# A change to a kernel

A Trainium2 kernel in Tile. Each change is traced through the code before it is run; then its result is given, and at the end why.

## The inputs

From the reference program:

~~~python
D_MODEL = 1024
BATCH = 1
SEQ = 256
DEPTH = 2
CHUNK = 64
N_A = DEPTH // 2
N_B = DEPTH - N_A
RET_HEADS = 4
RET_QK_DIM = D_MODEL // RET_HEADS
RET_V_DIM = 2 * D_MODEL // RET_HEADS
ROPE_BASE = 10000.0
FOX_HEADS = 16
FOX_HEAD_DIM = D_MODEL // FOX_HEADS
Q_BLOCK = 128
FORGET_BIAS = 3.0
D_FF = 2816
N_EXPERTS = 8
TOP_K = 2
D_FF_EXPERT = 3584
N_DENSE = (DEPTH + 1) // 2
N_MOE = DEPTH // 2
EPS = 1e-6
kernel_name = "yoco_retention_fox_moe_trunk"
_drawn_inputs = setup_inputs
def setup_inputs(seed: int = 0) -> dict:
    key = jax.random.key(seed)
    ks = jax.random.split(key, 32)
    D = D_MODEL
    f32 = jnp.float32
    def nrm(k, shape):
        return jax.random.normal(k, shape, f32)
    def w(k, shape, fan_in, scale=1.0):
        return nrm(k, shape) * (scale * fan_in ** -0.5)
    return {
        "x": nrm(ks[0], (BATCH, SEQ, D)),
        "c": nrm(ks[1], (BATCH, D)),
        "ada_w": w(ks[2], (DEPTH, D, 6 * D), D, 0.5),
        "ada_b": 0.02 * nrm(ks[3], (DEPTH, 6 * D)),
        "norm_g": 1.0 + 0.01 * nrm(ks[4], (DEPTH, 2, D)),
        "ret_w_in": w(ks[5], (N_A, D, 6 * D), D),
        "ret_w_o": w(ks[6], (N_A, 2 * D, D), 2 * D),
        "kv_ada_w": w(ks[7], (D, 2 * D), D, 0.5),
        "kv_ada_b": 0.02 * nrm(ks[8], (2 * D,)),
        "kv_norm_g": 1.0 + 0.01 * nrm(ks[9], (D,)),
        "fox_w_kv": w(ks[10], (D, 2 * D), D),
        "fox_w_f": w(ks[11], (D, FOX_HEADS), D),
        "fox_b_f": FORGET_BIAS + 0.1 * nrm(ks[12], (FOX_HEADS,)),
        "fox_w_qg": w(ks[13], (N_B, D, 2 * D), D),
        "fox_w_o": w(ks[14], (N_B, D, D), D),
        "ffn_w_gate": w(ks[15], (N_DENSE, D, D_FF), D),
        "ffn_w_up": w(ks[16], (N_DENSE, D, D_FF), D),
        "ffn_w_down": w(ks[17], (N_DENSE, D_FF, D), D_FF),
        "router_w": w(ks[18], (N_MOE, D, N_EXPERTS), D),
        "router_b": 0.01 * nrm(ks[19], (N_MOE, N_EXPERTS)),
        "moe_w_gate": w(ks[20], (N_MOE, N_EXPERTS, D, D_FF_EXPERT), D),
        "moe_w_up": w(ks[21], (N_MOE, N_EXPERTS, D, D_FF_EXPERT), D),
        "moe_w_down": w(ks[22], (N_MOE, N_EXPERTS, D_FF_EXPERT, D), D_FF_EXPERT),
        "final_ada_w": w(ks[23], (D, 2 * D), D, 0.5),
        "final_ada_b": 0.02 * nrm(ks[24], (2 * D,)),
        "final_norm_g": 1.0 + 0.01 * nrm(ks[25], (D,)),
    }
def setup_inputs(seed=0):
    import zlib
    import numpy as np
    out = dict(_drawn_inputs(seed))
    spreads = {}
    factors = {'norm_g': 4.051,
     'kv_ada_b': 7.619,
     'kv_norm_g': 8.0,
     'fox_w_f': 3.667,
     'fox_b_f': 8.0,
     'router_b': 4.41,
     'final_norm_g': 34.59,
     'final_ada_b': 2.995}
    for name, (base, spread) in spreads.items():
        noise = np.random.default_rng([zlib.crc32(name.encode()), seed]).standard_normal(out[name].shape)
        drawn = base * np.exp(spread * noise) if base else spread * noise
        out[name] = __import__('jax').numpy.asarray(drawn.astype(out[name].dtype))
    for name, factor in factors.items():
        out[name] = (out[name] * factor).astype(out[name].dtype)
    return out
~~~

## The kernel

This version passes the check below. Parts that the changes do not touch are left out, as marked.

~~~python
from contextlib import ExitStack
from functools import partial
import numpy as np
import concourse.bass as bass
import concourse.tile as tile
from concourse import mybir
from concourse._compat import with_exitstack
F32 = mybir.dt.float32
F32R = mybir.dt.float32r
I32 = mybir.dt.int32
AF = mybir.ActivationFunctionType
OP = mybir.AluOpType
AX = mybir.AxisListType
PSUM = bass.MemoryType.PSUM
D, S, KT, TT = 1024, 256, 8, 2
EPS = 1e-6
RH, CHUNK = 4, 64
FH = 16
DFF, NE, DFE = 2816, 8, 3584
NEG = -1e30
def constants():
    f = np.float32
    half = 128
# ... lines 24 to 41 left out
def trunk(ctx: ExitStack, tc: tile.TileContext, x, c, ada_w, ada_b, norm_g, ret_w_in, ret_w_o,
# ... lines 43 to 46 left out
    mm, vec, act = nc.tensor.matmul, nc.vector, nc.scalar
    def pool(name, bufs=1, **kw):
        return tc.tile_pool(name=name, bufs=bufs, reuse_waits="tile", **kw)
    keep = ctx.enter_context(pool("keep"))
    ps = ctx.enter_context(pool("ps", space=PSUM))
    wp = ctx.enter_context(pool("wp"))
    BANKS = {"mm": 4, "at": 4}
    def bank(shape, name="pm", tag="mm"):
        return ps.tile(shape, F32, tag=tag, bufs=BANKS[tag], name=name)
    def row_bcast(src, offset, n):
        return bass.AP(tensor=src.tensor, offset=src.offset + offset, ap=[[0, 128], [1, n]])
    def rearr(src, offset, pitch, kt, n):
        return bass.AP(tensor=src.tensor, offset=src.offset + offset,
                       ap=[[pitch, 128], [128 * pitch, kt], [1, n]])
    class Ring:
        def __init__(self, tag, dtype, n):
            self.tag, self.dtype, self.n = tag, dtype, 0
            self.base, self.more, self.phase = [(wp, n)], [], None
        def extend(self, p, n, phase):
            self.more, self.phase, self.n = [(p, n)], phase, 0
        def size(self, phase):
            return sum(k for _, k in self.slots(phase))
        def slots(self, phase):
            return (self.more if phase is not None and phase == self.phase else []) + self.base
        def tile(self, shape, phase=None):
            slots = self.slots(phase)
            i = self.n % sum(k for _, k in slots)
            self.n += 1
            for p, k in slots:
                if i < k:
                    return p.tile(shape, self.dtype, tag=self.tag, bufs=k, name=self.tag)
                i -= k
    NR, NW = 4, 6
    rawr, hir, lor = Ring("raw", F32, NR), Ring("whi", F32R, NW), Ring("wlo", F32R, NW)
    class Stream:
        def __init__(self):
            self.items, self.loaded, self.used, self.h = [], 0, 0, 0
            self.raws, self.made, self.spare = {}, [], 2
        def load(self, upto):
            while self.loaded < min(upto, len(self.items)):
                it = self.items[self.loaded]
                raw = rawr.tile(it["shape"], it.get("phase"))
                nc.sync.dma_start(raw, it["src"])
                self.raws[self.loaded] = raw
                self.loaded += 1
        def step(self, later):
            it = self.items[self.used]
            self.load(self.used + rawr.size(it.get("phase")))
            raw = self.raws[self.used]
            if "use" in it:
                later.append(partial(it["use"], raw, self.h))
                self.h = 1 - self.h
                if self.h == 0:
                    self.done()
                return
            _, k, n = it["shape"]
            i = self.h
            if it["by"] == "n":
                part, hs = raw[:, :, i * n // 2:(i + 1) * n // 2], [128, k, n // 2]
            else:
                part, hs = raw[:, i * k // 2:(i + 1) * k // 2, :], [128, k // 2, n]
            hi = hir.tile(hs, it["phase"])
            act.copy(hi, part)
            lo = lor.tile(hs, it["phase"])
            later.append(partial(vec.tensor_tensor, lo, part, hi.bitcast(F32), op=OP.subtract))
            self.made.append((hi, lo))
            self.h = 1 - i
            if self.h == 0:
                self.done()
        def done(self):
            del self.raws[self.used]
            self.used += 1
        def fill(self, spare, steps):
            later = []
            while self.used < len(self.items) and steps > 0:
                it = self.items[self.used]
                if "use" not in it and len(self.made) >= hir.size(it["phase"]) - spare:
                    break
                self.step(later)
                steps -= 1
            return later
        def half(self, steps=3):
            while not self.made:
                self.start()
            w = self.made.pop(0)
            later = self.fill(self.spare, steps)
            tick()
            for f in later:
                f()
            return w
        def start(self):
            later = []
            self.step(later)
            for f in later:
                f()
    stream = Stream()
    side, queue = [], []
    def tick():
        for g in side[::-1]:
            if next(g, "end") == "end":
                side.remove(g)
        if queue:
            g = queue.pop(0)
            if next(g, "end") != "end":
                side.append(g)
    def flush():
        while side or queue:
            tick()
    def split(hi, lo, src):
        act.copy(hi, src)
        vec.tensor_tensor(lo, src, hi.bitcast(F32), op=OP.subtract)
    p1 = ctx.enter_context(ExitStack())
# ... lines 159 to 162 left out
    ctx.enter_context(rpool("edge")).tile([128, 120], F32, name="edge")
    xin_pool = ctx.enter_context(ExitStack())
    xp = xin_pool.enter_context(rpool("xp"))
    crow = xp.tile([8, 128], F32, name="crow")
    nc.sync.dma_start(crow, c.rearrange("b (k p) -> (b k) p", p=128))
    cm = keep.tile([128, 904], F32, name="cm")
    nc.sync.dma_start(cm[:, :256], misc[:, :256])
    ident, ones, tri, stri, iota = (cm[:, i * 128:(i + 1) * 128] for i in range(5))
    fmask, prio = cm[:, 640:896], cm[:, 896:904]
    xt = xp.tile([128, TT, D], F32, name="xt")
    nc.sync.dma_start(xt, x.rearrange("b (t p) d -> p (b t) d", p=128))
    invd = keep.tile([128, 1], F32, name="invd")
    vec.memset(invd, 1.0 / D)
    epsc = keep.tile([128, 1], F32, name="epsc")
    keep.tile([128, 24], F32, name="keeppad")
    vec.memset(epsc, EPS)
    csil = keep.tile([128, KT], F32, name="csil")
    vcol = keep.tile([128, 152], F32, name="vcol")
    ng = lambda i: vcol[:, 112 + i * 8:120 + i * 8]
    kvg = vcol[:, 144:152]
    hT = np1.tile([128, KT, S], F32, name="hT")
    wf = np1.tile([128, KT, FH], F32, name="wf")
    bf = np1.tile([128, FH], F32, name="bf")
    rw = np1.tile([128, KT, 32], F32, name="rw")
    rb_ = np1.tile([128, 1], F32, name="rb_")
    fold = np1.tile([128, NE], F32, name="fold")
    cols, rowp, early_rows = {}, [], []
    def ada_add(acc, raw, kt, kt0=0):
        if kt == kt0:
            vec.tensor_scalar(acc, raw[:, kt % 2, :], csil[:, kt:kt + 1], None, op0=OP.mult)
        else:
            vec.scalar_tensor_tensor(acc, raw[:, kt % 2, :], csil[:, kt:kt + 1], acc, op0=OP.mult, op1=OP.add)
    def ada_acc():
        return np1.tile([128, D], F32, tag="adaacc", bufs=4, name="adaacc")
    def ada_col(acc, key, bias):
        yield
        pcs = [bank([128, 4, 128], name="pc", tag="at") for _ in range(2)]
        for i in range(8):
            nc.tensor.transpose(pcs[i // 4][:, i % 4, :], acc[:, i * 128:(i + 1) * 128], ident)
        yield
        t = keep.tile([128, 8], F32, name=f"ada_{key}")
# ... lines 204 to 209 left out
    def ada_row(acc, key, off, plus, times):
        t = keep.tile([128, D], F32, name=key)
        off_t = rowp[0].tile([128, D], F32, tag="rowb", name="rowb")
# ... lines 213 to 215 left out
        for n in range(2):
            sl = slice(n * 512, (n + 1) * 512)
            pr = bank([128, 512], name="pr", tag="at")
            mm(pr, ones, acc[:, n * 512:(n + 1) * 512], start=True, stop=True)
            vec.scalar_tensor_tensor(t[:, sl], pr, plus, off_t[:, sl], op0=OP.add, op1=OP.add)
        if times is not None:
            g = rowp[0].tile([128, D], F32, tag="rowb", name="rowg")
# ... lines 223 to 228 left out
    def col_sum(m, block, v, start, stop):
        if start and m % 4 == 0:
            pcs.append(bank([128, 4], name="pc", tag="at"))
        mm(pcs[m // 4][:, m % 4:m % 4 + 1], block, v, start=start and m % 4 == 0, stop=stop, skip_group_check=True)
    def first_items(name):
        src, off, pitch, _ = ada_src(0, name)
        acc = first[name] = ada_acc()
        on_pe = (0, 2) if name == "sh1" else ()
        def use(raw, kt):
            if kt in on_pe:
                for m in range(8):
                    col_sum(m, raw[:, kt % 2, m * 128:(m + 1) * 128], csil[:, kt:kt + 1], kt == on_pe[0], False)
                return
            if name == "sc1" or kt < KT - 2:
                ada_add(acc, raw, kt, 1 if 0 in on_pe else 0)
                return
            sl = slice(kt % 2 * 512, kt % 2 * 512 + 512)
            for k in range(2):
                vec.scalar_tensor_tensor(acc[:, sl], raw[:, k, sl], csil[:, KT - 2 + k:KT - 1 + k], acc[:, sl],
                                         op0=OP.mult, op1=OP.add)
        return [dict(src=rearr(src, off + s * 256 * pitch, pitch, 2, D), shape=[128, 2, D],
                     use=lambda raw, k, s=s: use(raw, 2 * s + k)) for s in range(4)]
    ADA = ("sh1", "sc1", "g1", "sh2", "sc2", "g2")
    def ada_src(l, name):
        i = ADA.index(name)
        return ada_w, l * D * 6 * D + i * D, 6 * D, vcol[:, l * 48 + i * 8:l * 48 + i * 8 + 8]
    kept = []
    def gap():
        if kept:
            g = kept.pop(0)
            next(g)
            next(g)
            queue.append(g)
            queue.extend(kept)
            kept.clear()
    def ada_items(src, offset, pitch, finish, keep_back=False, rows=False):
        hold = {}
        def use(raw, kt):
# ... lines 267 to 270 left out
                def late():
                    yield
                    yield
                    yield from finish(hold["acc"])
# ... lines 275 to 280 left out
        return [dict(src=rearr(src, offset + s * 256 * pitch, pitch, 2, D), shape=[128, 2, D],
                     use=lambda raw, k, s=s: use(raw, 2 * s + k)) for s in range(4)]
    def ada_cols(l, name, keep_back=False):
        src, off, pitch, bias = ada_src(l, name)
        return ada_items(src, off, pitch, lambda acc: ada_col(acc, f"{name}_{l}", bias), keep_back)
    def kv_cols(i, key, keep_back=False):
        return ada_items(kv_ada_w, i * D, 2 * D,
                         lambda acc: ada_col(acc, key, vcol[:, 96 + i * 8:104 + i * 8]), keep_back)
    def rows(src, off, pitch, key, bias, plus, times):
        return ada_items(src, off, pitch, lambda acc: ada_row(acc, key, bias, plus, times), rows=True)
    def gain(key, g, name):
        t = keep.tile([128, KT], F32, name=name)
        vec.scalar_tensor_tensor(t, cols[key], 1.0, g, op0=OP.add, op1=OP.mult)
        return t
    K8, K4, K2 = ([128, KT, 256], "n"), ([128, 4, 512], "k"), ([128, 2, D], "n")
    def want(src, offset, pitch, kind, phase=None):
        shape, by = kind
        return [dict(src=rearr(src, offset, pitch, shape[1], shape[2]), shape=shape, by=by, phase=phase)]
    def want4(src, offset, pitch, phase=None):
        return sum((want(src, offset + hf * 512 * pitch, pitch, K4, phase) for hf in range(2)), [])
    def mixed(weights, others, lo, hi):
        res, done = [], 0
        for i, w in enumerate(weights):
            res.append(w)
            upto = min(len(others), max(0, -(-len(others) * (i + 1 - lo) // max(1, hi - lo))))
            res += others[done:upto]
            done = max(done, upto)
        return res + others[done:]
    NJ, EJ = DFF // 256, DFE // 512
# ... lines 310 to 328 left out
    for j in range(4):
        wx += want(fox_w_o, j * 256 * D, D, K2)
    stream.items += first_items("sc1") + first_items("sh1")
    stream.items.insert(7, wr.pop(0))
    stream.items += mixed(
        wr + wf_ + wx,
        ada_cols(0, "g1") + ada_cols(0, "sh2") + ada_cols(0, "sc2") + ada_cols(0, "g2", True)
# ... lines 336 to 341 left out
    chunks = [(e, j, min(2, EJ - j)) for e in range(NE) for j in range(0, EJ, 2)]
    for before, chunk in zip([None] + chunks, chunks + [None]):
        if chunk:
            e, j, n = chunk
            for src in (moe_w_gate, moe_w_up):
                off = e * D * DFE + j * 512
                if n == 1:
                    stream.items += want4(src, off, DFE, "moe")
                else:
                    for k in range(0, KT, 2):
                        stream.items += want(src, off + k * 128 * DFE, DFE, K2, "moe")
        if before:
            e, j, n = before
            for i in range(2 * n):
                stream.items += want(moe_w_down, (e * DFE + j * 512 + i * 256) * D, D, K2, "moe")
    def rsqrt(p, v, shape, name):
        iv = p.tile(shape, I32, name=name + "i", tag="rs_i", bufs=2)
        y = p.tile(shape, F32, name=name + "y", tag="rs_y", bufs=2)
        t = p.tile(shape, F32, name=name + "t", tag="rs_t", bufs=2)
# ... lines 361 to 363 left out
        for _ in range(3):
# ... lines 365 to 369 left out
    def newton(r, u, v):
        vec.reciprocal(r, v)
        vec.tensor_tensor(u, u, r, op=OP.mult)
        vec.tensor_tensor(u, u, r, op=OP.mult)
        vec.scalar_tensor_tensor(r, u, 1.5, r, op0=OP.add, op1=OP.mult)
    class Norm:
        def __init__(self, p):
            self.p, self.sq, self.n = p, [], 0
            self.st = bank([128, TT], name="st", tag="at")
            self.v = p.tile([128, TT], F32, name="nv")
        def square(self, kt):
            if kt == 0:
                act.activation(self.v[:, 0:1], epsc, AF.Sqrt)
            sq = self.p.tile([128, S], F32, tag="mt", bufs=8, name="sq")
            act.activation(sq, hT[:, kt, :], AF.Square)
            self.sq.append(sq)
        def sum(self, upto=KT):
            while self.n < min(upto, len(self.sq)):
                for t in range(TT):
                    mm(self.st[:, t:t + 1], self.sq[self.n][:, t * 128:(t + 1) * 128], invd,
                       start=(self.n == 0 and t == 0), stop=(self.n == KT - 1), skip_group_check=True)
                self.n += 1
        def finish(self, fillers=(gap, gap)):
            self.sum()
            fillers[0]()
            p = self.p
            v = self.v
            act.activation(v, self.st, AF.Sqrt, bias=epsc)
            r = p.tile([128, TT], F32, name="nr")
            u = p.tile([128, TT], F32, name="nu")
            vec.tensor_scalar(u, self.st, EPS, -0.5, op0=OP.add, op1=OP.mult)
            newton(r, u, v)
            dg = p.tile([128, TT, 128], F32, name="dg")
            for t in range(TT):
                vec.tensor_scalar(dg[:, t, :], ident, r[:, t:t + 1], None, op0=OP.mult)
            self.rb = bank([128, S], name="rb", tag="at")
            mm(self.rb, ones, dg.rearrange("p t k -> p (t k)"), start=True, stop=True)
            fillers[1]()
        def modulate(self, g, sh, hi, lo=None):
            ts = []
            for kt in range(KT):
                t = self.p.tile([128, S], F32, tag="mt", bufs=8, name="mt")
                ts.append(t)
                vec.scalar_tensor_tensor(t, hT[:, kt, :], g[:, kt:kt + 1], self.rb, op0=OP.mult, op1=OP.mult)
            yield
            for kt, t in enumerate(ts):
                act.activation(hi[:, kt, :], t, AF.Identity, bias=sh[:, kt:kt + 1])
            if lo is not None:
                for kt, t in enumerate(ts):
                    vec.scalar_tensor_tensor(lo[:, kt, :], t, sh[:, kt:kt + 1], hi[:, kt, :].bitcast(F32),
                                             op0=OP.add, op1=OP.subtract)
                    yield
    def run(gen):
        for _ in gen:
            pass
    PASSES = ((0, 0), (1, 0), (0, 1))
    def proj_b(dst, xs, first=False):
        if first:
            w = [stream.half(), stream.half()]
            for i, (a, b) in enumerate(PASSES):
                for kt in range(KT):
                    for j in range(2):
                        mm(dst[:, j, :], w[j][a][:, kt, :], xs[b][:, kt, :], start=(kt + i + j == 0),
                           stop=(i == 2 and kt == KT - 1), skip_group_check=True)
            return
        for j in range(2):
            w = stream.half()
            for i, (a, b) in enumerate(PASSES):
                for kt in range(KT):
                    mm(dst[:, j, :], w[a][:, kt, :], xs[b][:, kt, :],
                       start=(kt == 0 and i == 0), stop=(kt == KT - 1 and i == 2))
    def proj_a(dsts, w, xs, kt0, nk, first, last):
        for t, dst in enumerate(dsts):
            for k in range(nk):
                for i, (a, b) in enumerate(PASSES):
                    mm(dst, xs[b][:, kt0 + k, t * 128:t * 128 + 128], w[a][:, k, :],
                       start=(first and k == 0 and i == 0), stop=(last and k == nk - 1 and i == 2))
    def proj_a4(dsts, xs):
        for i in range(4):
            proj_a(dsts, stream.half(), xs, i * 2, 2, i == 0, i == 3)
    def out_acc(acc, xs, nk, first, last, gcol=None, norm=None):
        for nt in range(KT):
            if nt % 4 == 0:
                w = stream.half(0 if last else 3)
            for k in range(nk):
                for i, (a, b) in enumerate(PASSES):
                    mm(acc[nt // 2][:, nt % 2, :], w[a][:, k, nt % 4 * 128:nt % 4 * 128 + 128], xs[b][:, k, :],
                       start=(first and nt % 2 == 0 and k == 0 and i == 0),
                       stop=(last and k == nk - 1 and i == 2), skip_group_check=True)
            if last:
                if nt % 2:
                    for m in (nt - 1, nt):
                        vec.scalar_tensor_tensor(hT[:, m, :], acc[m // 2][:, m % 2, :], gcol[:, m:m + 1],
                                                 hT[:, m, :], op0=OP.mult, op1=OP.add)
                        norm.square(m)
                norm.sum(nt - 2)
    def accs():
        return [bank([128, 2, S], name=f"acc{i}") for i in range(4)]
    vrow = xp.tile([128, 2, 128], F32, name="vrow")
# ... lines 469 to 471 left out
    act.dma_start(vrow[96:112, 0, :], kv_ada_b.rearrange("(k p) -> k p", p=128))
    stream.load(NR)
    pv = bank([128, KT], tag="at")
    nc.tensor.transpose(pv, crow, ident[0:8, 0:8])
    act.activation(csil, pv, AF.Silu)
    norm = Norm(np1)
    for kt in range(0, KT, 2):
        px = bank([128, 2, S], name="px")
        for j in range(2):
            for t in range(TT):
                nc.tensor.transpose(px[:, j, t * 128:(t + 1) * 128],
                                    xt[:, t, (kt + j) * 128:(kt + j + 1) * 128], ident)
        act.copy(hT[:, kt:kt + 2, :], px)
        norm.square(kt)
        norm.square(kt + 1)
        norm.sum(kt)
    for _ in range(4):
        stream.start()
    norm.finish()
    pv = bank([128, 152], tag="at")
    nc.tensor.transpose(pv[:, 112:152], vrow[0:40, 1, :], ident[0:40, 0:40])
    nc.tensor.transpose(pv[:, 0:112], vrow[0:112, 0, :], ident[0:112, 0:112])
    act.copy(vcol, pv)
    for _ in range(5):
        stream.start()
    g = ada_col(first["sc1"], "sc1_0", vcol[:, 8:16])
    next(g)
    next(g)
    next(g)
    for _ in range(4):
        stream.start()
    run(g)
    xin_pool.close()
    with ExitStack() as st:
        rp = st.enter_context(rpool("rp"))
        ah = rp.tile([128, KT, S], F32R, name="ah")
        al = rp.tile([128, KT, S], F32R, name="al")
        sh = keep.tile([128, KT], F32, name="ada_sh1_0")
        shift = norm.modulate(gain("sc1_0", ng(0), "G00"), sh, ah, al)
        next(shift)
        stream.start()
        los = []
        stream.step(los)
# ... lines 515 to 523 left out
        rot = rp.tile([128, 2, S], F32, name="rot")
        act.dma_start(rot, rope)
        xs = (ah, al)
        zs = {}
        def rotary(name, first=False):
            pq = bank([128, 2, S], name="pq")
            proj_b(pq, xs, first)
            t1 = rp.tile([128, 2, S], F32, tag="rt1", name="rt1")
            t2 = rp.tile([128, 2, S], F32, tag="rt2", name="rt2")
            q = rp.tile([128, 2, S], F32, tag=name, bufs=2, name=name)
            vec.tensor_tensor(t1, pq, rot[:, None, 0, :].to_broadcast([128, 2, S]), op=OP.mult)
            vec.tensor_tensor(t2, pq, rot[:, None, 1, :].to_broadcast([128, 2, S]), op=OP.mult)
            vec.tensor_tensor(q[:, 0, :], t1[:, 0, :], t2[:, 1, :], op=OP.subtract)
            vec.tensor_tensor(q[:, 1, :], t1[:, 1, :], t2[:, 0, :], op=OP.add)
            return q
        def token_major(name, fn):
            dst = [bank([128, 512], name="pa") for _ in range(TT)]
            proj_a4(dst, xs)
            o = rp.tile([128, TT, 512], F32, tag=name, bufs=2, name=name)
            for t in range(TT):
                act.activation(o[:, t, :], dst[t], fn)
            return o
        def mix(h, q, k, v, sg, dec):
            pst = bank([128, 384], name="pst", tag="at")
            for d in range(2):
                mm(pst[:, 0:256], k[:, d, 0:128], q[:, d, :], start=(d == 0), stop=(d == 1))
            for d in range(2):
                mm(pst[:, 256:384], k[:, d, 128:256], q[:, d, 128:256], start=(d == 0), stop=(d == 1))
            sd = rp.tile([128, 384], F32, tag="sd", bufs=1, name="sd")
            vec.tensor_tensor(sd, pst, dec, op=OP.mult)
            yield
            yield
            po = [bank([128, 512], name="po", tag="at") for _ in range(TT)]
            mm(po[0], sd[:, 0:128], v[:, 0, :], start=True, stop=True)
            mm(po[1], sd[:, 128:256], v[:, 0, :], start=True, stop=False)
            mm(po[1], sd[:, 256:384], v[:, 1, :], start=False, stop=True)
            mv = rp.tile([128, TT, 2], F32, tag="mv", bufs=2, name="mv")
            for t in range(TT):
                bs = rp.tile([128, 6], F32, tag="bs", bufs=2, name="bs")
                vec.bn_stats(bs, po[t])
                vec.bn_aggr(mv[:, t, :], bs)
            var = rp.tile([128, TT], F32, tag="var", bufs=2, name="var")
# ... lines 566 to 574 left out
            if h == 0:
                rp.tile([128, 32], F32, name="rppad")
            zh = rp.tile([128, 4, S], F32R, tag="zh", bufs=3, name="zh")
            zl = rp.tile([128, 4, S], F32R, tag="zl", bufs=3, name="zl")
            if h == 0:
                rp.tile([128, 16], F32, name="rppad2")
            zs[h] = (zh, zl)
            for kk in range(0, 4, 2):
                pz = bank([128, 2, S], name="pz", tag="at")
                for j in range(2):
                    for t in range(TT):
                        nc.tensor.transpose(pz[:, j, t * 128:(t + 1) * 128],
                                            sg[:, t, (kk + j) * 128:(kk + j + 1) * 128], ident)
                split(zh[:, kk:kk + 2, :], zl[:, kk:kk + 2, :], pz)
                yield
        for h in range(RH):
            if h == 1:
                act.dma_start(cm[:, 256:], misc[:, 256:])
                for i in (rw, rb_):
                    vec.memset(i, 0.0)
                vec.tensor_tensor(fold, ident[:, 0:NE], ident[:, 32:32 + NE], op=OP.add)
                for i in (64, 96):
                    vec.tensor_tensor(fold, fold, ident[:, i:i + NE], op=OP.add)
                act.dma_start(wf, fox_w_f.rearrange("(k p) h -> p k h", p=128))
                act.dma_start(bf, row_bcast(fox_b_f, 0, FH))
                act.dma_start(rw[:, :, 0:NE], router_w.rearrange("l (k p) e -> p (l k) e", p=128))
                act.dma_start(rb_[0:NE, :], router_b.rearrange("l e -> e l"))
            dec = rp.tile([128, 384], F32, tag="dec", bufs=2, name="dec")
            act.dma_start(dec, decay[:, h, :])
            q, k = rotary("qT", h == 0), rotary("kT")
            v, sg = token_major("v", AF.Copy), token_major("sg", AF.Silu)
            queue.append(mix(h, q, k, v, sg, dec))
        acc = accs()
        for h in range(RH):
            for kk in range(0, 4, 2):
                last = h == RH - 1 and kk == 2
                if last:
                    flush()
                    norm = Norm(np1)
                zh, zl = zs[h]
                out_acc(acc, (zh[:, kk:kk + 2, :], zl[:, kk:kk + 2, :]), 2, h == 0 and kk == 0, last,
                        cols.get("g1_0"), norm)
        norm.finish()
    with ExitStack() as st:
        fp = st.enter_context(rpool("fp"))
        mh = fp.tile([128, KT, S], F32R, name="mh")
        ml = fp.tile([128, KT, S], F32R, name="ml")
        run(norm.modulate(gain("sc2_0", ng(1), "G01"), cols["sh2_0"], mh, ml))
        xs = (mh, ml)
        acc = accs()
        hid = []
        for j in range(NJ + 1):
            if j < NJ:
                pg = bank([128, 2, S], name="pg", tag="at")
                proj_b(pg, xs, j == 0)
                hd = fp.tile([128, 2, S], F32, tag="hd", bufs=2, name="hd")
                act.activation(hd, pg, AF.Silu)
                pu = bank([128, 2, S], name="pu", tag="at")
                proj_b(pu, xs)
                vec.tensor_tensor(hd, pu, hd, op=OP.mult)
                hh = fp.tile([128, 2, S], F32R, tag="hh", bufs=2, name="hh")
                hl = fp.tile([128, 2, S], F32R, tag="hl", bufs=2, name="hl")
                if j == 0:
                    fp.tile([128, 16], F32, name="fppad")
                split(hh, hl, hd)
                hid.append((hh, hl))
            if j:
                last = j == NJ
                if last:
                    flush()
                    norm = Norm(np1)
                out_acc(acc, hid[j - 1], 2, j == 1, last, cols.get("g2_0"), norm)
        norm.finish()
    with ExitStack() as st:
        xp2 = st.enter_context(rpool("xp2"))
        S3 = [128, TT, FH]
        Ft = xp2.tile([128, TT, 80], F32, name="Ft")
        nsel = xp2.tile([80, FH], F32R, name="nsel")
        fz, fa, fe, fu, fl, fr = (xp2.tile(S3, F32, name=n) for n in ("fz", "fa", "fe", "fu", "fl", "fr"))
        mxs, sms = (xp2.tile([128, FH, 2], F32, name=n) for n in ("mx", "sm"))
        xp2.tile([128, 80], F32, name="xp2pad")
        kh = xp2.tile([128, KT, S], F32R, tag="kh", name="kh")
        kl = xp2.tile([128, KT, S], F32R, tag="kl", name="kl")
        qh = xp2.tile([128, KT, S], F32R, name="qh")
        ql = xp2.tile([128, KT, S], F32R, name="ql")
        xp2.tile([128, 16], F32, name="xp2pad2")
        rowp.append(xp2)
        side += early_rows
        Gk, Gq = gain("kvsc", kvg, "Gkv"), gain("sc1_1", ng(2), "G10")
        run(norm.modulate(Gk, cols["kvsh"], kh, kl))
        kv, xs = (kh, kl), (qh, ql)
        Fh = xp2.tile([80, 384], F32R, name="Fh")
        Fl = xp2.tile([80, 384], F32R, name="Fl")
        wfh = xp2.tile([128, KT, FH], F32R, name="wfh")
        wfl = xp2.tile([128, KT, FH], F32R, name="wfl")
        def forget():
            pfT = bank([FH, S], name="pfT", tag="at")
            for i, (a, b) in enumerate(PASSES):
                for kt in range(KT):
                    mm(pfT, (wfh, wfl)[a][:, kt, :], kv[b][:, kt, :], start=(i == 0 and kt == 0),
                       stop=(i == 2 and kt == KT - 1))
            fT = xp2.tile([128, S], F32, tag="fz2", bufs=2, name="fT")[0:FH, :]
            act.copy(fT, pfT)
            vec.memset(Ft, 0.0)
            yield
            yield
            pf = bank(S3, name="pf", tag="at")
            for t in range(TT):
                nc.tensor.transpose(pf[:, t, :], fT[:, t * 128:(t + 1) * 128], ident[0:FH, 0:FH])
            vec.tensor_tensor(fz, pf, bf[:, None, :].to_broadcast(S3), op=OP.add)
            vec.tensor_scalar(fa, fz, -1.0, None, op0=OP.mult)
            vec.tensor_tensor(fa, fa, fz, op=OP.max)
            act.activation(fe, fa, AF.Exp, scale=-1.0)
            yield
            yield
            vec.tensor_scalar(fu, fe, 1.0, None, op0=OP.add)
            act.activation(fl, fu, AF.Ln)
            vec.reciprocal(fr, fu)
            vec.tensor_scalar(fu, fu, -1.0, None, op0=OP.add)
            vec.tensor_tensor(fe, fe, fu, op=OP.subtract)
            vec.tensor_tensor(fe, fe, fr, op=OP.mult)
            yield
            yield
            vec.tensor_tensor(fl, fl, fe, op=OP.add)
            vec.tensor_scalar(fz, fz, 0.0, None, op0=OP.min)
            vec.tensor_tensor(fz, fz, fl, op=OP.subtract)
            for i in (0, 64):
                vec.tensor_scalar(nsel[i:i + FH, :], ident[i:i + FH, i:i + FH], -1.0, None, op0=OP.mult)
            yield
            yield
            pF = bank(S3, name="pF", tag="at")
            mm(pF[:, 0, :], tri, fz[:, 0, :], start=True, stop=True)
            mm(pF[:, 1, :], ones, fz[:, 0, :], start=True, stop=False)
            mm(pF[:, 1, :], tri, fz[:, 1, :], start=False, stop=True)
            for i in (0, 64):
                vec.tensor_copy(Ft[:, :, i:i + FH], pF)
            yield
            yield
            pFT = bank([80, 384], name="pFT", tag="at")
            for i, t in enumerate((0, 0, 1)):
                nc.tensor.transpose(pFT[:, i * 128:(i + 1) * 128], Ft[:, t, :], ident)
            split(Fh, Fl, pFT)
            yield
        def early():
            yield from norm.modulate(Gq, cols["sh1_1"], qh, ql)
        kT = xp2.tile([128, KT, S], F32, name="fkT")
        def keys(j):
            pk = bank([128, 2, S], name="pk")
            proj_b(pk, kv, j == 0)
            act.copy(kT[:, 2 * j:2 * j + 2, :], pk)
        def queries(j):
            pk = bank([128, 2, S], name="pk")
            proj_b(pk, xs)
            q = xp2.tile([128, 2, S], F32, tag="fqT", bufs=2, name="fqT")
            act.activation(q, pk, AF.Copy, scale=0.125)
            return q
        def inverse(sg):
            yield
            for n in range(4):
                part = sg[:, n * 128:(n + 1) * 128]
                vec.tensor_scalar(part, part, 1.0, None, op0=OP.add)
                vec.reciprocal(part, part)
                yield
        def out_gates(j):
            pk = bank([128, 2, S], name="pk")
            proj_b(pk, xs)
            sg = xp2.tile([128, 2, S], F32, tag="fsg", bufs=2, name="fsg")
            act.activation(sg, pk, AF.Exp, scale=-1.0)
            sgs[j] = sg
            side.append(inverse(sg.rearrange("p k n -> p (k n)")))
        def values(n):
            dst = [bank([128, 512], name="pv2") for _ in range(TT)]
            proj_a4(dst, kv)
            for t in range(TT):
                act.copy(vv[:, t, n * 512:(n + 1) * 512], dst[t])
        sgs = {}
        def pair(p, q):
            j, i = p // 2, p % 2
            heads = (2 * p, 2 * p + 1)
            yield
            pSs = [bank([128, 384], name="pS", tag="at") for _ in heads]
            for f in (Fh, Fl):
                for a, h in enumerate(heads):
                    sel = nsel[a * 64:a * 64 + FH, h:h + 1].to_broadcast([FH, 128])
                    mm(pSs[a], sel, f[a * 64:a * 64 + FH, :], start=(f is Fh), stop=False, skip_group_check=True)
            for t, sl in enumerate((slice(0, 128), slice(128, 384))):
                for a in range(2):
                    rows = slice(a * 64, a * 64 + 64)
                    mm(pSs[a][:, sl], q[rows, i, t * 128:t * 128 + 128], kT[rows, p, 0:t * 128 + 128],
                       start=False, stop=True, skip_group_check=True)
            dms = []
            for a, h in enumerate(heads):
                pS = pSs[a]
                dm = xp2.tile([128, 384], F32, tag="dm", bufs=3, name="dm")
# ... lines 769 to 780 left out
            yield
            for dm, h in zip(dms, heads):
                sm = sms[:, h, :]
                vec.reciprocal(sm, sm)
# ... lines 785 to 788 left out
            for dm in dms:
                pT = bank([128, 384], name="pT", tag="at")
                for b in range(3):
                    nc.tensor.transpose(pT[:, b * 128:(b + 1) * 128], dm[:, b * 128:(b + 1) * 128], ident)
                pts = xp2.tile([128, 384], F32, tag="pts", bufs=2, name="pts")
                act.copy(pts, pT)
                ptss.append(pts)
            yield
            oT = bank([128, S], name="oT", tag="at")
            for t in range(2):
                for a, h in enumerate(heads):
                    rows = slice(a * 64, a * 64 + 64)
                    mm(oT[rows, t * 128:256], vv[:, t, h * 64:h * 64 + 64], ptss[a][:, t * 256:t * 128 + 256],
                       start=(t == 0), stop=(t == 1), skip_group_check=True)
            z = xp2.tile([128, S], F32, tag="fz2", bufs=2, name="fz2")
            vec.tensor_tensor(z, oT, sgs[j][:, i, :], op=OP.mult)
            act.copy(fzh[:, p, :], z)
            yield
            vec.tensor_tensor(fzl[:, p, :], z, fzh[:, p, :].bitcast(F32), op=OP.subtract)
            yield
        def pause():
            yield
        side.append(early())
        keys(0)
        split(wfh, wfl, wf)
        keys(1)
        keys(2)
        side.append(forget())
        keys(3)
        vv = xp2.tile([128, TT, D], F32, name="vv")
        values(0)
        values(1)
        fzh = xp2.tile([128, KT, S], F32R, tag="kh", name="fzh")
        fzl = xp2.tile([128, KT, S], F32R, tag="kl", name="fzl")
        for j in range(4):
            q = queries(j)
            queue += [pair(2 * j, q), pause(), pair(2 * j + 1, q), pause()]
            out_gates(j)
        acc = accs()
        for j in range(4):
            if j == 3:
                flush()
                norm = Norm(np1)
            out_acc(acc, (fzh[:, 2 * j:2 * j + 2, :], fzl[:, 2 * j:2 * j + 2, :]), 2, j == 0, j == 3,
                    cols.get("g1_1"), norm)
    mo = ctx.enter_context(rpool("mo"))
    wp2 = ctx.enter_context(rpool("wp2"))
    rawr.extend(wp2, 4, "moe")
    mth = mo.tile([128, TT, D], F32R, name="mth")
    mtl = mo.tile([128, TT, D], F32R, name="mtl")
    htok = mo.tile([128, TT, D], F32, name="htok")
    P0 = mo.tile([128, TT, 2, 128], F32R, tag="P", name="P")
    gates = mo.tile([128, TT, NE], F32, name="gates")
    posm = mo.tile([128, TT, NE], F32, name="posm")
    flag = mo.tile([128, 1], I32, name="flag")
    mo.tile([128, 8], F32, name="mopad")
    stream.load(stream.used + rawr.size("moe"))
    with ExitStack() as st:
        rt = st.enter_context(rpool("rt"))
        strir, onesr = (rt.tile([128, 128], F32R, name=n) for n in ("strir", "onesr"))
        act.copy(strir, stri)
        act.copy(onesr, ones)
        phts = []
        def turn_h(t):
            for n in range(2):
                pm = bank([128, 4, 128], name="pht")
                for k in range(4):
                    nc.tensor.transpose(pm[:, k, :], hT[:, n * 4 + k, t * 128:(t + 1) * 128], ident)
                phts.append((htok[:, t, n * 512:(n + 1) * 512], pm.rearrange("p k n -> p (k n)")))
        norm.finish([partial(turn_h, 0), partial(turn_h, 1)])
        for dst, src in phts[:2]:
            act.copy(dst, src)
        m32 = rt.tile([128, KT, S], F32, name="m32")
        run(norm.modulate(gain("sc2_1", ng(3), "G11"), cols["sh2_1"], m32))
        for dst, src in phts[2:]:
            act.copy(dst, src)
        pl = bank([128, S], name="pl", tag="at")
        for kt in range(KT):
            c = kt % 4 * 32
            mm(pl[c:c + 32, :], rw[:, kt, :], m32[:, kt, :], start=(kt < 4), stop=(kt >= 4), skip_group_check=True)
        for f in stream.fill(0, 1):
            f()
        lgT = rt.tile([128, S], F32, name="lgT")
        act.activation(lgT, pl, AF.Identity, bias=rb_)
        pms = []
        for t in range(TT):
            for n in range(2):
                pm = bank([128, 4, 128], name="pmt")
                for k in range(4):
                    nc.tensor.transpose(pm[:, k, :], m32[:, n * 4 + k, t * 128:(t + 1) * 128], ident)
                pm = pm.rearrange("p k n -> p (k n)")
                sl = slice(n * 512, (n + 1) * 512)
                act.copy(mth[:, t, sl], pm)
                pms.append((mtl[:, t, sl], pm, mth[:, t, sl].bitcast(F32)))
        sh3 = [128, TT, NE]
        b8 = lambda a: a[:, :, None].to_broadcast(sh3)
        lg = bank(sh3, name="lg", tag="at")
        for t in range(TT):
            mm(lg[:, t, :], lgT[:, t * 128:(t + 1) * 128], fold, start=True, stop=True)
        prb = prio[:, None, :].to_broadcast(sh3)
        def top(src, name):
            m = mo.tile([128, TT], F32, name=name + "m")
            vec.tensor_reduce(m, src, axis=AX.X, op=OP.max)
            eq = rt.tile(sh3, F32, name=name + "e")
            vec.tensor_tensor(eq, src, b8(m), op=OP.is_equal)
            vec.tensor_tensor(eq, eq, prb, op=OP.mult)
            pm_ = rt.tile([128, TT], F32, name=name + "p")
            vec.tensor_reduce(pm_, eq, axis=AX.X, op=OP.max)
            oh = mo.tile(sh3, F32, name=name + "o")
            vec.tensor_tensor(oh, eq, b8(pm_), op=OP.is_equal)
            return m, oh
        m1, oh1 = top(lg, "t1")
        lg2 = rt.tile(sh3, F32, name="lg2")
        vec.scalar_tensor_tensor(lg2, oh1, -3e38, lg, op0=OP.mult, op1=OP.add)
        m2, oh2 = top(lg2, "t2")
        sel = rt.tile(sh3, F32R, name="sel")
# ... lines 905 to 922 left out
        cmax = rt.tile([128, 1], F32, name="cmax")
        rt.tile([128, 40], F32, name="rtpad")
# ... lines 925 to 927 left out
    def weigh():
        e2, g1 = (mo.tile([128, TT], F32, name=n) for n in ("e2", "g1"))
# ... lines 930 to 936 left out
        t8 = mo.tile(sh3, F32, name="t8")
# ... lines 938 to 943 left out
    with ExitStack() as st:
        ep = st.enter_context(pool("ep"))
        idr = ep.tile([128, 128], F32R, name="idr")
        act.copy(idr, ident)
        ex = {}
        def gather(e, P=None):
            pair = (e, e + 1)
            if P is None:
                P = mo.tile([128, TT, 2, 128], F32R, tag="P", name="P")
# ... lines 953 to 956 left out
            xes = [[ep.tile([128, KT, 128], F32R, tag=nm, bufs=3, name=nm) for nm in ("xeh", "xel")] for _ in pair]
# ... lines 958 to 972 left out
            for i in range(2):
# ... lines 974 to 976 left out
                PT = ex[e + i]["PT"] = ep.tile([128, S], F32R, tag="PT", bufs=3, name="PT")
                act.copy(PT, pPT)
                yield
        def turn(hds, res, after=0):
            for _ in range(after):
                yield
            for hd in hds:
                yield
                pT = bank([128, 4, 128], name="pTe", tag="at")
                for k in range(4):
                    nc.tensor.transpose(pT[:, k, :], hd[:, k * 128:(k + 1) * 128], ident)
                hh = ep.tile([128, 4, 128], F32R, tag="ehh", bufs=2, name="ehh")
                hl = ep.tile([128, 4, 128], F32R, tag="ehl", bufs=2, name="ehl")
                split(hh, hl, pT)
                res.append((hh, hl))
        yd = []
        def down(e, j, n, res):
# ... lines 994 to 1001 left out
            yh = ep.tile([128, D], F32R, tag="yh", name="yh")
            yl = ep.tile([128, D], F32R, tag="yl", name="yl")
            ys = []
            for c in range(2):
                y = ep.tile([128, 512], F32, tag="y", bufs=2, name="y")
# ... lines 1007 to 1011 left out
        def scatter(e, yh, yl):
            PT = ex[e]["PT"]
            yield
            for n in range(2):
                sl = slice(n * 512, (n + 1) * 512)
                for t in range(TT):
                    yield
                    pz = bank([128, 512], name="psc", tag="at")
                    mm(pz, PT[:, t * 128:(t + 1) * 128], yh[:, sl], start=True, stop=False)
                    mm(pz, PT[:, t * 128:(t + 1) * 128], yl[:, sl], start=False, stop=True)
                    vec.scalar_tensor_tensor(htok[:, t, sl], pz, gates[:, t, e:e + 1], htok[:, t, sl],
                                             op0=OP.mult, op1=OP.add)
        g0 = gather(0, P0)
        for _ in range(8):
# ... lines 1026 to 1028 left out
        for e, j, n in chunks:
# ... lines 1030 to 1035 left out
            for _ in range(2):
# ... lines 1037 to 1044 left out
                if len(pgu) == 1:
                    for pd in pds:
                        hd = ep.tile([128, 512], F32, tag="ehd", bufs=2, name="ehd")
# ... lines 1048 to 1067 left out
    with ExitStack() as st:
        fn = st.enter_context(pool("fn"))
        ss, v, r, u = (fn.tile([128, TT], F32, name=n) for n in ("fss", "fv", "fr", "fu"))
        act.activation(v[:, 0:1], epsc, AF.Sqrt)
        os = []
        for t in range(TT):
            sq = fn.tile([128, D], F32, tag="fsq", bufs=2, name="fsq")
            act.activation(sq, htok[:, t, :], AF.Square, accum_out=ss[:, t:t + 1])
            o = fn.tile([128, D], F32, tag="fo", bufs=2, name="fo")
# ... lines 1077 to 1087 left out
def overflow(tc, pool, bank, rawr, ident, iota, posm, gates, mth, mtl, htok, g2row, pick,
             moe_w_gate, moe_w_up, moe_w_down):
    nc = tc.nc
    mm, vec, act = nc.tensor.matmul, nc.vector, nc.scalar
    with ExitStack() as st:
        op = st.enter_context(pool("ov"))
        with tc.For_i(0, NE, 1) as e:
            pk = op.tile([128, NE], F32, name="o_pk")
            nc.sync.dma_start(pk, pick[bass.ds(e, 1), :, :].rearrange("o p e -> p (o e)"))
            pe = op.tile([128, TT], F32, name="o_pe")
            ge = op.tile([128, TT], F32, name="o_ge")
            sc = op.tile([128, TT, NE], F32, name="o_sc")
# ... lines 1100 to 1103 left out
            P = op.tile([128, TT, 128], F32, name="o_P")
# ... lines 1105 to 1109 left out
            gs = op.tile([128, 1], F32, name="o_gs")
            vec.tensor_copy(gs, pg[:, 0:1])
            PT = op.tile([128, S], F32, name="o_PT")
# ... lines 1113 to 1116 left out
            xe = op.tile([128, KT, 128], F32, name="o_xe")
# ... lines 1118 to 1128 left out
            y = op.tile([128, D], F32, name="o_y")
            vec.memset(y, 0.0)
            for j in range(DFE // 512):
                pgu = []
                for w_ in (moe_w_gate, moe_w_up):
                    pd = bank([128, 512], name="o_pd")
                    for hf in range(2):
                        w = rawr.tile([128, 4, 512])
# ... lines 1137 to 1143 left out
                sg = op.tile([128, 512], F32, name="o_sg")
# ... lines 1145 to 1149 left out
                hT = op.tile([128, 4, 128], F32, name="o_hT")
                vec.tensor_copy(hT, pT)
                pd = [bank([128, 512], name="o_py") for _ in range(2)]
                for hf in range(2):
                    w = rawr.tile([128, 2, D])
# ... lines 1155 to 1170 left out
_INS = ["x", "c", "ada_w", "ada_b", "norm_g", "ret_w_in", "ret_w_o", "kv_ada_w", "kv_ada_b",
# ... lines 1172 to 1174 left out
def kernel(**inputs):
# ... lines 1176 to 1182 left out
    for name, a in data.items():
        a = np.ascontiguousarray(a)
        arrays[f"in_{name}_dram"] = a
        args.append(nc.dram_tensor(f"in_{name}_dram", a.shape, mybir.dt.from_np(a.dtype),
                                   kind="ExternalInput").ap())
    args.append(nc.dram_tensor("out_0_dram", (1, S, D), F32, kind="ExternalOutput").ap())
# ... lines 1189 to 1193 left out
~~~

## The check

Each version is built for the chip and then run in the instruction-level simulator with its race detector on. The run must end, and the outputs must be finite and agree with the reference within bounds. A version can fail by a data race, a semaphore race, a deadlock, NaN or inf, wrong values, a read of memory that it has not written, or a refusal by the build. The simulator fills memory that was never written with NaN and refuses most reads of bytes that still belong to an earlier tile. Tile gives a tile its slot at its first write; tiles of one tag take their slots in the order in which the code first writes them, while other ready work may be reordered; a deadlock over slots is found when the kernel is built. The race detector takes semaphore waits and drains, with what follows from them, as order. Queue order serves between TensorE's matmuls and transposes, except in the row-tile case below; on another engine it does not order a compute instruction's write after an earlier compute instruction's read, whatever the distance. It also counts as data races, when nothing orders them, two engines on one PSUM bank and 32-partition quadrant, reads included; two matmuls from different row tiles of one tiling mode into one bank and quadrant; and two Pool instructions in which different Q7 cores both read or both write the same 16 partitions, the cores being counted from each operand's start partition. A wait on an engine's compute instruction covers its earlier compute instructions. Most reads of SBUF or PSUM bytes last written under another tensor's name are refused, padding included.

## Change 1, to the kernel above

~~~diff
--- before.py
+++ after.py
@@ -125,12 +125,13 @@
                 self.step(later)
                 steps -= 1
             return later
-        def half(self, steps=3):
+        def half(self, steps=3, beside=True):
             while not self.made:
                 self.start()
             w = self.made.pop(0)
             later = self.fill(self.spare, steps)
-            tick()
+            if beside:
+                tick()
             for f in later:
                 f()
             return w
@@ -389,9 +390,13 @@
                     mm(self.st[:, t:t + 1], self.sq[self.n][:, t * 128:(t + 1) * 128], invd,
                        start=(self.n == 0 and t == 0), stop=(self.n == KT - 1), skip_group_check=True)
                 self.n += 1
-        def finish(self, fillers=(gap, gap)):
+        def finish(self, fillers=(gap, gap), spans=()):
+            if spans:
+                busy(spans[0])
             self.sum()
             fillers[0]()
+            if spans:
+                busy(spans[1])
             p = self.p
             v = self.v
             act.activation(v, self.st, AF.Sqrt, bias=epsc)
@@ -405,6 +410,8 @@
             self.rb = bank([128, S], name="rb", tag="at")
             mm(self.rb, ones, dg.rearrange("p t k -> p (t k)"), start=True, stop=True)
             fillers[1]()
+            if spans:
+                busy(*spans[2:])
         def modulate(self, g, sh, hi, lo=None):
             ts = []
             for kt in range(KT):
@@ -422,7 +429,21 @@
     def run(gen):
         for _ in gen:
             pass
+    def busy(*ns):
+        for n in ns:
+            mm(bank([128, 512], name="idle")[:, 0:n], ident, cm[:, 0:n], start=True, stop=True)
     PASSES = ((0, 0), (1, 0), (0, 1))
+    SPANS = (256, 512, 512)
+    def proj_b2(dsts, xs):
+        w = [stream.half(beside=False) for _ in range(4)]
+        for i, (a, b) in enumerate(PASSES):
+            for kt in range(KT):
+                for j in range(4):
+                    mm(dsts[j // 2][:, j % 2, :], w[j][a][:, kt, :], xs[b][:, kt, :], start=(kt + i + j % 2 == 0),
+                       stop=(i == 2 and kt == KT - 1), skip_group_check=True)
+            tick()
+            if i:
+                tick()
     def proj_b(dst, xs, first=False):
         if first:
             w = [stream.half(), stream.half()]
@@ -614,7 +635,7 @@
                 zh, zl = zs[h]
                 out_acc(acc, (zh[:, kk:kk + 2, :], zl[:, kk:kk + 2, :]), 2, h == 0 and kk == 0, last,
                         cols.get("g1_0"), norm)
-        norm.finish()
+        norm.finish(spans=SPANS)
     with ExitStack() as st:
         fp = st.enter_context(rpool("fp"))
         mh = fp.tile([128, KT, S], F32R, name="mh")
@@ -626,11 +647,16 @@
         for j in range(NJ + 1):
             if j < NJ:
                 pg = bank([128, 2, S], name="pg", tag="at")
-                proj_b(pg, xs, j == 0)
+                if j:
+                    proj_b(pg, xs)
+                else:
+                    pu = bank([128, 2, S], name="pu", tag="at")
+                    proj_b2((pg, pu), xs)
                 hd = fp.tile([128, 2, S], F32, tag="hd", bufs=2, name="hd")
                 act.activation(hd, pg, AF.Silu)
-                pu = bank([128, 2, S], name="pu", tag="at")
-                proj_b(pu, xs)
+                if j:
+                    pu = bank([128, 2, S], name="pu", tag="at")
+                    proj_b(pu, xs)
                 vec.tensor_tensor(hd, pu, hd, op=OP.mult)
                 hh = fp.tile([128, 2, S], F32R, tag="hh", bufs=2, name="hh")
                 hl = fp.tile([128, 2, S], F32R, tag="hl", bufs=2, name="hl")
@@ -644,7 +670,7 @@
                     flush()
                     norm = Norm(np1)
                 out_acc(acc, hid[j - 1], 2, j == 1, last, cols.get("g2_0"), norm)
-        norm.finish()
+        norm.finish(spans=SPANS)
     with ExitStack() as st:
         xp2 = st.enter_context(rpool("xp2"))
         S3 = [128, TT, FH]
@@ -718,10 +744,14 @@
         def early():
             yield from norm.modulate(Gq, cols["sh1_1"], qh, ql)
         kT = xp2.tile([128, KT, S], F32, name="fkT")
-        def keys(j):
-            pk = bank([128, 2, S], name="pk")
-            proj_b(pk, kv, j == 0)
-            act.copy(kT[:, 2 * j:2 * j + 2, :], pk)
+        def keys(js):
+            pks = [bank([128, 2, S], name="pk") for _ in js]
+            if len(js) == 2:
+                proj_b2(pks, kv)
+            else:
+                proj_b(pks[0], kv)
+            for j, pk in zip(js, pks):
+                act.copy(kT[:, 2 * j:2 * j + 2, :], pk)
         def queries(j):
             pk = bank([128, 2, S], name="pk")
             proj_b(pk, xs)
@@ -809,12 +839,11 @@
         def pause():
             yield
         side.append(early())
-        keys(0)
+        keys((0, 1))
         split(wfh, wfl, wf)
-        keys(1)
-        keys(2)
+        keys((2,))
         side.append(forget())
-        keys(3)
+        keys((3,))
         vv = xp2.tile([128, TT, D], F32, name="vv")
         values(0)
         values(1)
~~~

### Trace

1. The diff, in order.
   - `half(self, steps=3, beside=True)`: makes its `tick()` optional.
   - `finish`: gains `spans`, with three possible `busy` calls.
   - `busy`: writes new PSUM tiles "idle", tag "mm", from `ident` and `cm[:, 0:n]`.
   - `proj_b2`: takes four weight halves at once, fills two banks of two 256-column groups, and ticks after each pass.
   - Retention and FFN ends: `norm.finish(spans=SPANS)`.
   - FFN `j == 0`: `pg` and `pu` (tag "at") are filled together.
   - `keys(js)`: keys 0 and 1 together in two "mm" banks, then 2, then 3.

2. Names and operands of `busy`. It is a closure called only after `cm` exists. `SPANS` = (256, 512, 512), so one call comes before `sum`, one after `fillers[0]()`, and `spans[2:]` gives one more: three matmuls. Stationary `ident` is [128,128] F32 and moving `cm[:, 0:n]` is F32. The widest output is 512 fp32 = 2048 bytes, one bank. `mm(pr, ones, acc[...512])` has the same form, and TensorE writes PSUM only, as here.

3. Who writes `cm[:, 0:512]`? `cm[:, :256]` is loaded at the start, and `act.dma_start(cm[:, 256:], misc[:, 256:])` runs at `h == 1`. Both `finish(spans=...)` calls come after the whole `for h in range(RH)` loop. The product is never read, so its value does not matter. The bytes are written under the name `cm` before the read.

4. Slots of the idle tiles. Before the first such `finish`, `accs()` holds all 4 "mm" banks. Idle 1 needs one of them. The accumulators' last readers are the `scalar_tensor_tensor` lines of `out_acc` with `last`, already traced and needing nothing from an idle tile. Idle 1 to 3 have no reader and end with their own write. The next "mm" tiles are the FFN accumulators, then the second trio, then `pk` of `keys`. Each gets a bank through a release, so VectorE's read is ordered before TensorE's write. A bank collision would need a missing wait, and that tile release supplies it.

5. Could an idle write disturb `self.st`, whose sum is open across `busy(spans[0])`? `st` is in an "at" bank. The Trainium skill's PSUM page states that a first matmul clears the written-bits of its own 2 KiB bank only. The `st` bits stand.

6. Flags in `proj_b2`. `start=(kt + i + j % 2 == 0)` is true only for i=0, kt=0, j=0 and j=2.
   - j=0: clears bank `dsts[0]`, writes columns 0..255.
   - j=1: no start, finds columns 256..511 clear, overwrites.
   - j=2 and j=3: the same in `dsts[1]`.
   - Middle trip i=1, kt=4: all four add.
   - Last, i=2, kt=7: stop for all four.
   
   Each group gets 24 matmuls, as in `proj_b`. TensorE writes land in issue order. Tick work between passes uses its own tiles, and live tiles do not share a bank.

7. Which weights? Before, `pg` took halves 1 and 2, `pu` halves 3 and 4; now `w[0], w[1]` go to `dsts[0]` and `w[2], w[3]` to `dsts[1]`. Keys 0 and 1 map likewise. Each K8 half is [128,8,128], so `w[j][a][:, kt, :]` gives 128 output partitions. The assignment is unchanged.

8. Weight ring. `NW = 6`, and `fill` stops at `len(self.made) >= 6 - 2`. The `last` `out_acc` calls `half(0)` twice, so up to 4 made become 2. Then in `proj_b2`:
   - pop 1: 1 made, filled to at most 4; held 1, live at most 5.
   - pop 2: live 6.
   - pop 3: 3 held + 4 made = 7.
   - pop 4: 8.
   
   So the 7th `act.copy(hi, part)` needs the slot of `w[0]`, whose readers are matmuls written later in the code. `first=True` in the old `proj_b` reached only 6. Is this a cycle?

9. Follow the waits. Copy 7 waits for the release of `w[0]`, which waits for its last matmul in pass 2. Those matmuls need halves 1 to 4, `xs`, and the two banks. Halves 1 to 4 are earlier in both tags and have slots without 7 or 8. Their raws are earlier in the raw ring, where `load(self.used + rawr.size(...))` keeps 4 raws and the prior ones have all readers traced. `xs` was fully produced by `run(norm.modulate(...))`. Tile sets the slot at first write and lets other ready work move ahead, so the matmuls can be placed before copy 7. Later raw loads stall behind copies 7 and 8, but no matmul of the group reads them. The same holds for `lo`. No cycle; only the run-ahead is lost.

10. "at" banks at FFN j=0. `finish` calls `gap`, which may advance a kept generator twice and leave two `pcs` banks written. The old code ticked inside `half` before the first matmul; now the first tick follows pass 0. Live before pass 0: `pcs` 2, while `st` is free after `v` and `u`, and `rb` after `modulate`. `pg` and `pu` take two banks: 4 in all. If `pu` had to reuse a `pcs` bank, it would wait for that bank's readers on the other engines, whose own operands come from transposes already issued. The lines of `ada_col` after `t` are left out, but the printed pair of transposes and the following `yield` show this shape. This closes on the count of four.

11. Ticks between passes with `pg` and `pu` open. Another `ada_col` may take 2 banks, making 4. A second one's transposes can be traced before the first's copy-out, since `side[::-1]` goes newest first; they then wait for a read that is itself ready. Passes 1 and 2 already own their banks, so nothing they need is behind that wait.

12. Tick counts. FFN j=0 had 4 ticks and now has 1+2+2 = 5. Keys had 8 and now have 5+2+2 = 9. `early()` needs 9 resumes to write `ql` fully; keys give 9 and `values` 8 more before `queries(0)`. `forget()` is still appended before the last key, so its ticks are unchanged. `Fh` is ready no later than before.

13. `early()` reads `norm.rb`. Its first resume moves after pass 0 of keys 0 and 1. `rb` stays in an "at" bank, while the keys use "mm" banks, so they do not wait for it. It takes all 8 "mt" tiles, freed by the Gk modulate already run. `norm` is rebound only at `j == 3`, long after.

14. Ada accumulators. Without ticks across four halves, at most 12 steps run; 4 or so are weight halves, leaving about 8 use steps, one accumulator of four items. `adaacc` has 4 slots, and a waiting one would depend on transposes that need nothing from it. The hidden body of `use` is not needed for that count.

15. Weighing. Nothing found gives wrong numbers, an unwritten read or an illegal operand. The riskiest new access is the 7th and 8th `whi`/`wlo` write, traced before the readers of `w[0]` and `w[1]`. It is closed by the matmul line reading only `w[0]` to `w[3]`, which hold slots already. If that failed, it would be a slot deadlock at build. The forecast is a pass.

Verdict before the run: it passes the check (chance of passing: 83 in 100).

### Result

The version deadlocked.

~~~text
DeadlockException: Deadlock detected!
Tile whi_4808 (needed by I-4809, InstTensorCopy from kernel.py::109) is waiting for a slot of tag 'whi' (without tag= or offset=, a tile's tag is its name) of pool 'wp' (bufs=6); all of that tag's slots are held by whi_4536, whi_4564, whi_4781, whi_4784, whi_4795, whi_4798.
Tile pc_4921 (needed by I-4926, InstMatmult from kernel.py::202) is waiting for a slot of tag 'at' of pool 'ps' (bufs=4); all of that tag's slots are held by pc_4689, pc_4690, pc_4920, rb_4712.
Tile raw_4986 (needed by I-4987, InstDMACopy from kernel.py::89) is waiting for a slot of tag 'raw' (without tag= or offset=, a tile's tag is its name) of pool 'wp' (bufs=4); all of that tag's slots are held by raw_4787, raw_4793, raw_4804, raw_4806.
If the tiles on a line above must be live at the same time, raise bufs= for their tag or give some of them another tag.
  line 1218, in kernel: with _tile.TileContext(nc) as tc:
~~~

## Trying a fix

whi_4808, the seventh `whi`, is written before the passes of `proj_b2` release `w[0]` and `w[1]` (whi_4536, whi_4564). Step 8 counts this; step 9 dismisses it. This is `keys((0, 1))`: rb_4712 still awaits `early()`, and FFN's `pg` and `pu` are not among the `at` holders. `act.copy` I-4809 waits, and the `lo` subtraction behind it. The message fits readers of pc_4689, pc_4690 and rb_4712, traced in the first `tick()`, queued behind those two. A later tick writes pc_4920; transpose I-4926 cannot get pc_4921, and pass 2, behind it on TensorE, never frees `w[0]`. raw_4986 waits behind unread raws. Four pops before any matmul, filling `made` to 4, set it off. Popped plus made halves must stay within six; capping in `half` serves both callers and keeps the interleaved ticks.

~~~diff
--- before.py
+++ after.py
@@ -126,9 +126,9 @@
                 steps -= 1
             return later
-        def half(self, steps=3, beside=True):
+        def half(self, steps=3, beside=True, held=0):
             while not self.made:
                 self.start()
             w = self.made.pop(0)
-            later = self.fill(self.spare, steps)
+            later = self.fill(max(self.spare, held), steps)
             if beside:
                 tick()
@@ -436,5 +436,5 @@
     SPANS = (256, 512, 512)
     def proj_b2(dsts, xs):
-        w = [stream.half(beside=False) for _ in range(4)]
+        w = [stream.half(beside=False, held=i + 1) for i in range(4)]
         for i, (a, b) in enumerate(PASSES):
             for kt in range(KT):
~~~

With `held` at 1 to 4, `made` is capped at 4, 4, 3 and 2, so live halves number at most 5, 6, 6 and 6. No copy before the passes needs a slot of `w[0]`, hence the readers of the `at` banks can run and pass 2 is reached. Two halves remain for the next call, which refills. The risk is a later slot cycle hidden by this one, since the stream and ticks after `keys` are shifted; arithmetic and operands are unchanged. Chance of passing: 82 in 100.

The patched version passed the check.

The run confirms that capping held plus made halves at six lets the build order every instruction and the check pass; the patched version was not run on a chip. It cures the fault. The queue positions of the readers of pc_4689, pc_4690 and rb_4712 were not shown by the run, and those of the first two rest partly on the left-out lines of `ada_col`. The patch gives up run-ahead on pops 3 and 4 and keeps the ticks between passes.

## Why change 1 failed

The deciding rule is that a tag's slot comes back only after its tile's last access, together with an engine's fixed order, in which whatever stands behind a copy waiting for such a slot waits too; step 9 of the trace uses the first part, and the message lists the tiles that hold the slots but not the link between the waits. Before the change, `proj_b` with `first` popped two halves ahead of its matmuls, so two held and four made just filled `NW = 6`, and its ticks came before the first pass.

On a chip. The build stops while the instructions are being ordered, so no program exists and nothing reaches a chip.

The trace in hindsight. Step 8 found the right place and counted rightly: "So the 7th `act.copy(hi, part)` needs the slot of `w[0]`". Step 9 then dismissed it with "the matmuls can be placed before copy 7". It checked only the operands of the matmuls, and took permission to reorder for a promise that nothing between the passes could hold them up.

Step 11, written about the FFN, said a waiting transpose needs "a read that is itself ready", without asking whether that read stood behind copy 7. Its close, "nothing they need is behind that wait", looked only at the banks of passes 1 and 2 and not at their place after the waiting transpose on TensorE. Step 15 repeated the error when it called the 7th and 8th writes closed. Step 14's "4 or so are weight halves" is low against step 8, where two made halves grow to eight live ones and so six are new; its conclusion does not turn on this.

Step 13 saw that `rb` stays in an "at" bank for `early()`, but closed because the keys use "mm". It never added `rb` to the two `pcs` that a `gap` leaves open and the two more of another `ada_col`: five tiles for four "at" banks. Step 10 did the bank count for the FFN and not for the keys. Joining steps 8, 11 and 13 would have shown the risk before the run.

To carry over. When a change holds more ring tiles ahead of their readers, count held plus prefetched tiles against the ring. If a prefetch exceeds it, check that nothing queued ahead of the reader that frees its slot waits, through any engine or any other slot, for work behind that copy.
